# A change to a kernel

A Trainium2 kernel in raw Bass. Each change is traced through the code before it is run; then its result is given, and at the end why.

## The inputs

From the reference program:

~~~python
D_MODEL = 1024
BATCH = 1
SEQ = 1024
DEPTH = 2
GRID_W = 64
CTX_LEN = 256
EPS = 1e-6
NEG_INF = -1e30
HEAD_DIM = 64
N_Q_HEADS = (D_MODEL // 2) // HEAD_DIM
N_KV_HEADS = N_Q_HEADS // 4
Q_GROUP = N_Q_HEADS // N_KV_HEADS
WINDOW = 128
BLOCK = 128
ROPE_BASE = 10000.0
ATT_WIDTH = N_Q_HEADS * HEAD_DIM
KV_WIDTH = N_KV_HEADS * HEAD_DIM
GM_WIDTH = D_MODEL // 2
GM_GROUPS = 8
GM_GROUP_DIM = GM_WIDTH // GM_GROUPS
CHUNK = 128
Q_END = ATT_WIDTH
KV_END = Q_END + 2 * KV_WIDTH
IN_WIDTH = KV_END + 2 * GM_WIDTH
MIX_WIDTH = ATT_WIDTH + GM_WIDTH
POOL_SIZES = (2, 4, 8, 16)
POOL_GROUPS = len(POOL_SIZES)
POOL_GROUP_DIM = D_MODEL // POOL_GROUPS
D_FF_DENSE = 256 * ((8 * D_MODEL // 3 + 255) // 256)
N_EXPERTS = 8
TOP_K = 2
D_FF_EXPERT = 7 * D_MODEL // 2
N_EVEN = (DEPTH + 1) // 2
N_ODD = DEPTH // 2
kernel_name = "hybrid_window_gmlp_pool_moe_dit"
_drawn_inputs = setup_inputs
def setup_inputs(seed: int = 0) -> dict:
    key = jax.random.key(seed)
    ks = jax.random.split(key, 24)
    D = D_MODEL
    f32 = jnp.float32
    nrm = lambda k, shp, s: jax.random.normal(k, shp, f32) * s
    return {
        "x": nrm(ks[0], (BATCH, SEQ, D), 1.0),
        "c": nrm(ks[1], (BATCH, D), 1.0),
        "ctx": nrm(ks[2], (BATCH, CTX_LEN, D), 1.0),
        "c_ctx": nrm(ks[3], (D,), 1.0),
        "w_ada": nrm(ks[4], (DEPTH, D, 6 * D), D ** -0.5),
        "b_ada": nrm(ks[5], (DEPTH, 6 * D), 0.02),
        "w_in": nrm(ks[6], (N_EVEN, D, IN_WIDTH), D ** -0.5),
        "attn_sink": nrm(ks[7], (N_EVEN, N_Q_HEADS), 1.0),
        "gm_gain": 1.0 + nrm(ks[8], (N_EVEN, GM_WIDTH), 0.1),
        "gm_w_s": nrm(ks[9], (N_EVEN, GM_GROUPS, CHUNK, CHUNK), CHUNK ** -0.5),
        "gm_b_s": 1.0 + nrm(ks[10], (N_EVEN, GM_GROUPS, CHUNK), 0.1),
        "w_out": nrm(ks[11], (N_EVEN, MIX_WIDTH, D), MIX_WIDTH ** -0.5),
        "ffn_w_gate": nrm(ks[12], (N_EVEN, D, D_FF_DENSE), D ** -0.5),
        "ffn_w_up": nrm(ks[13], (N_EVEN, D, D_FF_DENSE), D ** -0.5),
        "ffn_w_down": nrm(ks[14], (N_EVEN, D_FF_DENSE, D), D_FF_DENSE ** -0.5),
        "pool_w": nrm(ks[15], (N_ODD, POOL_GROUPS, POOL_GROUP_DIM, POOL_GROUP_DIM), POOL_GROUP_DIM ** -0.5),
        "pool_scale": 1.0 + nrm(ks[16], (N_ODD, D), 0.1),
        "router_w": nrm(ks[17], (N_ODD, D, N_EXPERTS), D ** -0.5),
        "moe_w_gate": nrm(ks[18], (N_ODD, N_EXPERTS, D, D_FF_EXPERT), D ** -0.5),
        "moe_w_up": nrm(ks[19], (N_ODD, N_EXPERTS, D, D_FF_EXPERT), D ** -0.5),
        "moe_w_down": nrm(ks[20], (N_ODD, N_EXPERTS, D_FF_EXPERT, D), D_FF_EXPERT ** -0.5),
        "final_gain": 1.0 + nrm(ks[21], (D,), 0.1),
    }
def setup_inputs(seed=0):
    import zlib
    import numpy as np
    out = dict(_drawn_inputs(seed))
    spreads = {}
    factors = {'attn_sink': 31.127}
    for name, (base, spread) in spreads.items():
        noise = np.random.default_rng([zlib.crc32(name.encode()), seed]).standard_normal(out[name].shape)
        drawn = base * np.exp(spread * noise) if base else spread * noise
        out[name] = __import__('jax').numpy.asarray(drawn.astype(out[name].dtype))
    for name, factor in factors.items():
        out[name] = (out[name] * factor).astype(out[name].dtype)
    return out
~~~

## The kernel

This version passes the check below. Parts that the changes do not touch are left out, as marked.

~~~python
import itertools
from contextlib import ExitStack
import numpy as np
import concourse.bass as bass
from concourse import mybir
P = 128
D = 1024
SEQ = 1024
CTX_LEN = 256
DEPTH = 2
GRID_W = 64
EPS = 1e-6
NEG_INF = -1e30
HEAD = 64
Q_HEADS = D // 2 // HEAD
KV_WIDTH = Q_HEADS // 4 * HEAD
Q_END = Q_HEADS * HEAD
KV_END = Q_END + 2 * KV_WIDTH
# ... lines 19 to 31 left out
KD = D // P
TX = SEQ // P
TC = CTX_LEN // P
CHUNK_FF = 256
FB = CHUNK_FF // P
TOKENS = 512
# ... lines 38 to 66 left out
    out["band"] = np.stack([full[:, tile[i], tile[i]] for i in (0, 1, TX - 1)], 1)
# ... lines 68 to 82 left out
    def sem(name):
        used.append(nc.alloc_semaphore(f"{phase}_{name}"))
        return used[-1]
    ctx.callback(clear)
    return sem
def modulation_phase(nc, mod, dram, keep, first_load):
    F, R = mybir.dt.float32, mybir.dt.float32r
    ACT, ALU = mybir.ActivationFunctionType, mybir.AluOpType
    ctx = ExitStack()
    with ctx:
        def sb(n, s, d=F):
            return ctx.enter_context(nc.sbuf_tensor(f"mod_{n}", s, d))
# ... lines 95 to 99 left out
        sem = phase_semaphores(nc, ctx, "mod")
# ... lines 101 to 108 left out
        square = sb("square", [P, D])
# ... lines 110 to 121 left out
        squared, rooted, inverted, normed, eps_ok = (sem(n) for n in ("squared", "rooted", "inverted", "normed", "eps_ok"))
# ... lines 123 to 129 left out
        def _(sp):
# ... lines 131 to 134 left out
            def load_w(n):
# ... lines 136 to 138 left out
                sp.dma_start(b_sb[n % WBUF][:, :], mod["b_ada"][0, s].partition_broadcast(P)).then_inc(w_ld[n % WBUF], 16)
# ... lines 140 to 207 left out
        def _(act):
# ... lines 209 to 211 left out
            for g, (first, tiles, _) in enumerate(GROUPS):
                act.wait_ge(x_ld[g], 16)
                for t in range(first, first + tiles):
                    if t:
                        act.wait_ge(squared, t)
                    act.activation(square[:, :], x_sb[:, t, :], ACT.Square, accum_out=sums[:, t:t + 1]).then_inc(squared, 1)
                act.wait_ge(squared, first + tiles)
# ... lines 219 to 222 left out
            for first, tiles, col in GROUPS:
                w = tiles * P
                for k in range(KD):
# ... lines 226 to 232 left out
                    act.activation(keep["x_hi"][:, k, first * P:first * P + w], x_full[:, i % 2, 0:w], ACT.Copy)\
# ... lines 234 to 281 left out
        def _(pool):
            pool.wait_ge(keep["first_ld"], 16)
            for j in range(2):
                rows = slice(j * KD // 2, (j + 1) * KD // 2)
                pool.tensor_copy(keep["w_first_hi"][:, rows, :], keep["w_first_raw"][:, rows, :]).then_inc(w_rounded, 1)
                pool.wait_ge(w_rounded, j + 1)
# ... lines 288 to 294 stand in the diff
    with ctx:
        def sb(n, s, d=F):
            return ctx.enter_context(nc.sbuf_tensor(f"proj_{n}", s, d))
        def ps(n, s):
            bank = ctx.enter_context(nc.psum_tensor(f"proj_{n}_ps", [P, 512], F))
            if len(s) == 3:
                return bank[:, 0:s[1] * s[2]].rearrange("p (a b) -> p a b", a=s[1])
# ... lines 302 to 315 stand in the diff
        vec_ps = ps("vec", [P, 512])
        w_mod = [nc.alloc_sbuf_tensor_at(f"proj_w_mod{i}", [P, KD // 2, D], F, offset=keep["q_parts_at"] + i * (KD // 2) * D * 4)
                 for i in range(2)]
        mod_acc = [nc.alloc_sbuf_tensor_at(f"proj_mod_acc{i}", [P, D], F, offset=keep["k_parts_at"] + i * D * 4) for i in range(2)]
# ... lines 320 to 322 left out
        rounded, split, mm, turned, turned_out, ready, chain, squared = (
            sem(n) for n in ("rounded", "split", "mm", "turned", "turned_out", "ready", "chain", "squared"))
        left = {"dve": sem("left_dve"), "act": sem("left_act")}
# ... lines 326 to 338 left out
        def _(sp):
            rows = w_in.rearrange("a (k p) f -> p (a k) f", p=P)
            for i, piece in enumerate(PIECES):
                if i >= 2:
                    sp.wait_ge(mm, last_unit[i - 2] + 1)
                to, done = raw[i % 2], raw_ld[i % 2]
                at = {"q0": 0, "q1": W, "kv": Q_END, "u0": KV_END, "u1": KV_END + W, "v0": KV_END + 2 * W,
                      "v1": KV_END + 3 * W}[piece]
                if i > 1:
                    sp.dma_start(to[:, :, :], rows[:, :, at:at + W]).then_inc(done, 16)
# ... lines 349 to 354 stand in the diff
        def _(pe):
            def turn(u):
                if who[u] == "act":
                    return
# ... lines 359 to 377 left out
            for u, (i, t) in enumerate(UNITS):
# ... lines 379 to 382 left out
                if u >= BANKS:
                    pe.wait_ge(left[who[u - BANKS]], nth[u - BANKS])
                bank = out_ps[u % BANKS]
                here = slice(t * P, (t + 1) * P)
                for k in range(KD):
                    wh, wl = w_hi[i % 2][:, k, :], w_lo[i % 2][:, k, :]
# ... lines 389 to 398 left out
        def _(act):
            def round_piece(i):
# ... lines 401 to 406 left out
                act.activation(w_hi[i % 2][:, :, :], raw[i % 2][:, :, :], ACT.Copy).then_inc(rounded, 1)
            def copy_turned(u):
# ... lines 409 to 413 left out
                if piece == "kv" and t == 0:
                    act.wait_ge(vec_mm, PROJ_VECTORS)
                    act.activation(keep["vec_part"][:, :], vec_ps[0:VEC_ROWS, :], ACT.Copy).then_inc(vec_out, 1)
                if piece[0] == "q":
                    to = keep["q_parts"][:, 4 * int(piece[1]):4 * int(piece[1]) + 4, t * P:(t + 1) * P]
                    act.activation(to, turn_ps[i % 2][:, :, :], ACT.Copy, scale=float(HEAD) ** -0.5).then_inc(turned_out, 1)
# ... lines 420 to 423 left out
            for u, (i, t) in enumerate(UNITS):
# ... lines 425 to 430 left out
                if who[u] == "act":
# ... lines 432 to 434 left out
                    act.activation(to, out_ps[u % BANKS][:, :], ACT.Gelu_apprx_tanh).then_inc(left["act"], 1)
                    if PIECES[i][0] == "v":
                        act.wait_ge(left["act"], nth[u])
                        if gelus:
                            act.wait_ge(squared, gelus)
                        gelus += 1
                        act.activation(square[:, :], to, ACT.Square, accum_out=keep["v_sums"][:, t, half:half + 1])\
                           .then_inc(squared, 1)
# ... lines 443 to 445 left out
        def _(dve):
            chain_n = [0]
            def link(ins):
                chain_n[0] += 1
                ins.then_inc(chain, 1)
                dve.wait_ge(chain, chain_n[0])
# ... lines 452 to 455 left out
            def rotate(u, t, heads):
# ... lines 457 to 468 left out
                if heads == 4:
                    dve.sem_inc(left["dve"], 1)
# ... lines 471 to 486 left out
            for u, (i, t) in enumerate(UNITS):
# ... lines 488 to 513 left out
                dve.tensor_copy(keep["v"][:, t, :], out_ps[u % BANKS][:, P:2 * P]).then_inc(left["dve"], 1)
# ... lines 515 to 523 left out
        def _(pool):
# ... lines 525 to 527 left out
            for j in range(MOD_LOADS):
                layer, vec = REST_VECTORS[j // 2]
                if j >= 2:
                    pool.wait_ge(summed, (j - 1) * KD // 2)
                rows = slice(j % 2 * D // 2, (j % 2 + 1) * D // 2)
                pool.dma_start(w_mod[j % 2][:, :, :], w_ada[layer, rows, vec * D:(vec + 1) * D].rearrange("(k p) f -> p k f", p=P))\
# ... lines 534 to 540 stand in the diff
    with ctx:
        def sb(n, s, d=F):
            return ctx.enter_context(nc.sbuf_tensor(f"att_{n}", s, d))
        def ps(n, s):
            return ctx.enter_context(nc.psum_tensor(f"att_{n}_ps", s, F))
        sem = phase_semaphores(nc, ctx, "att")
        CTX = TC * P
        GROUP = Q_HEADS // (KV_WIDTH // HEAD)
        KEYS = 3 * P + CTX
        GM = D // 2
        def top_sb(n, s, d=F):
# ... lines 552 to 562 stand in the diff
        PROBS = 4
        prob = [sb(f"prob{i}", [P, KEYS]) for i in range(PROBS)]
        prob_t = [sb(f"prob_t{i}", [P, 3 + TC, GROUP, P]) for i in range(2)]
        NEAR = 512
        FAR = NEAR - CTX
# ... lines 568 to 574 stand in the diff
        v_made, v_rooted, v_rstd_ok = (sem(n) for n in ("v_made", "v_rooted", "v_rstd"))
        vec_ps, w_s_ps = score_ps[0][0:VEC_ROWS, 0:512], score_ps[1][:, :].rearrange("p (g t) -> p g t", g=GM_GROUPS)
        STEPS = [(n, h) for n in range(TX) for h in range(Q_HEADS)]
        VECTORS = REST_VECTORS[PROJ_VECTORS:]
        def band(n):
# ... lines 580 to 590 stand in the diff
                    sp.wait_ge(summed, (j - 1) * KD // 2)
                rows = slice(j % 2 * D // 2, (j % 2 + 1) * D // 2)
                sp.dma_start(w_mod[j % 2][:, :, :], w_ada[layer, rows, vec * D:(vec + 1) * D].rearrange("(k p) f -> p k f", p=P))\
                  .then_inc(w_mod_ld[j % 2], 16)
            def load_gating():
                sp.dma_start(w_s[:, :, :], gm["w_s"].rearrange("a g t s -> t (a g) s")).then_inc(w_s_ld, 16)
                sp.dma_start(gain[:, :], gm["gain"][0, :].partition_broadcast(P)).then_inc(gain_ld, 16)
                at = 0
                for layer, vectors in ((0, range(2, 6)), (1, range(6))):
                    rows = b_ada[layer, vectors[0] * D:(vectors[-1] + 1) * D].rearrange("(r d) -> r d", d=512)
                    sp.dma_start(vec_bias[at:at + 2 * len(vectors), :], rows).then_inc(vec_ld, 16)
                    at += 2 * len(vectors)
                sp.dma_start(keep["gm_bias"][:, :], gm["b_s"].rearrange("a g t -> t (a g)")).then_inc(keep["gm_bias_ld"], 16)
# ... lines 604 to 607 left out
            blocks = gm["w_out"].rearrange("a (k p) f -> p (a k) f", p=P)
            for b in range(W_OUT_BLOCKS):
                k = slice(b * W_OUT_ROWS, (b + 1) * W_OUT_ROWS)
                j = 2 * len(VECTORS) - 2 + b * W_OUT_ROWS // (KD // 2)
                sp.wait_ge(summed, (j + 1) * KD // 2)
                sp.dma_start(keep["w_out_raw"][:, k, :], blocks[:, k, :]).then_inc(keep["w_out_ld"][b], 16)
        @block.tensor
# ... lines 615 to 621 stand in the diff
                    pe.wait_ge(made, 2)
                if s >= 2:
                    pe.wait_ge(exp_ok, s - 1)
                q = keep["q_parts"][:, h, n * P:(n + 1) * P]
                for part in range(2):
                    k = keep["k_parts"][:, 2 * side + part, :]
                    pe.matmul(near, q, k[:, first:last], start=(part == 0), stop=False)
# ... lines 629 to 635 stand in the diff
                first, last, _ = band(n)
                pe.wait_ge(scaled, s + 1)
                if s:
                    pe.wait_ge(copied, s)
                for j in range((last - first + CTX) // P):
                    x = pe.transpose(turn_ps[:, FAR + j * P:FAR + (j + 1) * P], prob[s % PROBS][:, j * P:(j + 1) * P],
                                     keep["ident"][:, :])
                x.then_inc(turned, 1)
            def value(g, quarter):
                n, h = STEPS[g * GROUP]
                first, last, _ = band(n)
                side = h // (Q_HEADS // 2)
# ... lines 648 to 654 left out
                for m, odd in itertools.product(here, range(2)):
                    at, tile = tiles[m]
                    out = out_ps[g % 2][odd * HEAD:(odd + 1) * HEAD, 0:GROUP // 2 * P].rearrange("p (a q) -> p a q", q=P)
                    x = pe.matmul(out, keep["v"][:, tile, cols], prob_t[g % 2][:, at, odd:GROUP:2, :],
# ... lines 659 to 661 left out
            def add_vector(i):
                if i == 0:
                    pe.wait_ge(exp_ok, S - 1)
# ... lines 665 to 672 left out
            def turn_w_s(half):
                if half == 0:
                    pe.wait_ge(w_s_ld, 16)
                    pe.wait_ge(exp_ok, S)
# ... lines 677 to 692 left out
        def _(dve):
            chain_n = [0]
            def link(ins):
                chain_n[0] += 1
                ins.then_inc(chain, 1)
                dve.wait_ge(chain, chain_n[0])
            def maxima(s):
                n, h = STEPS[s]
                first, last, _ = band(n)
                dve.wait_ge(scored, s + 1)
                link(dve.reduce_max(top[:, h:h + 1], score_ps[s % 2][:, FAR:NEAR + last - first], AX.X))
                dve.tensor_scalar(minus[n % 2][:, h:h + 1], top[:, h:h + 1], sinks[:, h:h + 1], -1.0, ALU.max, ALU.mult)\
                   .then_inc(minus_ok, 1)
            def inverse_of(s):
                b = s % 3
                dve.wait_ge(exp_ok, s + 1)
# ... lines 709 to 728 left out
            def scale_v(t):
                if t == 0:
                    dve.wait_ge(v_rstd_ok, 1)
                    dve.wait_ge(gain_ld, 16)
                dve.scalar_tensor_tensor(keep["v_gm"][:, t, :], keep["v_gm"][:, t, :], v_rstd[:, t:t + 1], gain[:, :],
# ... lines 734 to 740 stand in the diff
            for s in range(S + 9):
                if s < S:
                    maxima(s)
# ... lines 744 to 755 left out
                if s == S + TX - 1:
                    dve.wait_ge(vec_mm, 1)
                    dve.wait_ge(vec_ld, 32)
# ... lines 759 to 767 stand in the diff
                n, h = STEPS[s]
                first, last, _ = band(n)
                b, less, keys = s % 3, minus[n % 2][:, h:h + 1], last - first + CTX
                act.wait_ge(minus_ok, s + 1)
                if s >= PROBS:
                    act.wait_ge(turned, s - PROBS + 1)
                act.activation(sink_exp[b][:, :], sinks[:, h:h + 1], ACT.Exp, bias=less)
                act.activation(prob[s % PROBS][:, 0:keys], score_ps[s % 2][:, FAR:FAR + keys], ACT.Exp, bias=less,
                               accum_out=sums[b][:, :]).then_inc(exp_ok, 1)
            def copy_turned(s):
                n, h = STEPS[s]
                first, last, _ = band(n)
# ... lines 780 to 783 left out
                act.activation(prob_t[g % 2][:, 0:keys // P, h, :],
                               turn_ps[:, FAR:FAR + keys].rearrange("p (a q) -> p a q", q=P), ACT.Copy).then_inc(copied, 1)
# ... lines 786 to 791 left out
            for half in range(2):
                act.wait_ge(w_turned, half + 1)
                act.activation(keep["w_s_t"][:, 4 * half:4 * half + 4, :], w_s_ps[:, 4 * half:4 * half + 4, :], ACT.Copy)
        @block.gpsimd
        def _(pool):
            for s, (n, h) in enumerate(STEPS):
                first, last, _ = band(n)
                row = prob[s % PROBS][:, 0:last - first + CTX]
                pool.wait_ge(inverse_ok, s + 1)
                pool.tensor_scalar(row, row, inverse[s % 3][:, 0:1], None, ALU.mult).then_inc(scaled, 1)
def mixer_output_phase(nc, gm, ffn_w, dram, keep):
    F, R = mybir.dt.float32, mybir.dt.float32r
    ACT, ALU = mybir.ActivationFunctionType, mybir.AluOpType
    ctx = ExitStack()
    with ctx:
        def sb(n, s, d=F):
            return ctx.enter_context(nc.sbuf_tensor(f"mix_{n}", s, d))
# ... lines 809 to 813 left out
        sem = phase_semaphores(nc, ctx, "mix")
        KB, BLOCKS = W_OUT_ROWS, W_OUT_BLOCKS
        w_raw = keep["w_out_raw"]
        assert nc.sbuf_base == keep["w_out_raw_at"]
        w_lo = sb("w_lo", [P, KD, D], R)
        w_hi = sb("w_hi", [P, KD, D], R)
        first = ctx.enter_context(nc.sbuf_tensor("mix_first", [VEC_ROWS, 2, P], F, side="right"))
        assert nc.sbuf_base == keep["gm_bias_at"]
# ... lines 822 to 824 left out
        eps, ssum, sroot, srstd = (
            ctx.enter_context(nc.sbuf_tensor(f"mix_{n}", [P, w], F, side="right"))
# ... lines 827 to 840 left out
        w_rounded, w_split, made, col_mm, gate_mm, col_ok, gate_ok, mod_st, eps_ok, mixed, gm_ok = (
            sem(n) for n in ("w_rounded", "w_split", "made", "col_mm", "gate_mm", "col_ok", "gate_ok", "mod_st", "eps_ok", "mixed", "gm_ok"))
        turned, cat_rounded, cat_split, y_mm, y_read, x_ok, squared, s_root, s_rstd, x_normed = (
            sem(n) for n in ("turned", "cat_rounded", "cat_split", "y_mm", "y_read", "x_ok", "squared", "s_root",
# ... lines 845 to 881 left out
        def _(pool):
            pool.memset(first[:, :, :], 0.0).then_inc(made, 1)
            pool.wait_ge(made, 1)
            pool.memset(first[0:1, 0, :], 1.0)
            pool.memset(first[0:2, 1, :], 1.0).then_inc(made, 1)
            pool.wait_ge(made, 2)
            pool.memset(first[0:1, 1, :], 0.0).then_inc(made, 1)
        @block.tensor
        def _(pe):
# ... lines 891 to 900 left out
            pe.wait_ge(made, 3)
# ... lines 902 to 973 left out
        def _(act):
            def round_w(b):
                k = slice(b * KB, (b + 1) * KB)
                act.wait_ge(w_ld[b], 16)
                act.activation(w_hi[:, k, :], w_raw[:, k, :], ACT.Copy).then_inc(w_rounded, 1)
# ... lines 979 to 988 left out
            def norm(t):
# ... lines 990 to 992 left out
                act.activation(x_norm[t], x_new[t % 2][:, :], ACT.Square, accum_out=ssum[:, t:t + 1]).then_inc(squared, 1)
                act.wait_ge(squared, t + 1)
                act.activation(sroot[:, t:t + 1], ssum[:, t:t + 1], ACT.Sqrt, scale=1.0 / D, bias=eps[:, 0:1]).then_inc(s_root, 1)
                act.wait_ge(s_rstd, t + 1)
                act.activation(x_norm[t], x_new[t % 2][:, :], ACT.Copy, scale=srstd[:, t:t + 1]).then_inc(x_normed, 1)
            def ready_tokens(k):
# ... lines 999 to 1004 left out
                act.activation(ffn_x[:, k, 0, :], ffn_x_raw[:, k, 1, :], ACT.Copy).then_inc(tok_rounded, 1)
            def round_first(side):
                act.wait_ge(keep["ffn_first_ld"], 32)
                act.wait_ge(turned, TX)
                act.activation(first_hi[:, :, side, :], first_raw[:, :, side, :], ACT.Copy).then_inc(first_rounded, 1)
# ... lines 1010 to 1012 left out
            for half in range(2):
                act.wait_ge(gate_mm, half + 1)
                act.activation(keep["gate0"][:, half * 512:(half + 1) * 512], gate_ps[half][:, :], ACT.Copy).then_inc(gate_ok, 1)
# ... lines 1016 to 1028 left out
        def _(dve):
            dve.memset(eps[:, :], EPS).then_inc(eps_ok, 1)
            def rest_w(b):
                k = slice(b * KB, (b + 1) * KB)
                dve.wait_ge(w_rounded, b + 1)
                dve.tensor_tensor(w_lo[:, k, :], w_raw[:, k, :], w_hi[:, k, :].bitcast(F), ALU.subtract).then_inc(w_split, 1)
# ... lines 1035 to 1105 left out
def pool_phase(nc, pool_scale, router_w, ident, dram, keep):
    F, R = mybir.dt.float32, mybir.dt.float32r
    ACT, ALU = mybir.ActivationFunctionType, mybir.AluOpType
    ctx = ExitStack()
    with ctx:
        def sb(n, s, d=F):
            return ctx.enter_context(nc.sbuf_tensor(f"pool_{n}", s, d))
# ... lines 1113 to 1117 left out
        sem = phase_semaphores(nc, ctx, "pool")
# ... lines 1119 to 1121 left out
        GD = D // G
        band, edge, weights, x_norm = (keep[n] for n in ("pool_band", "pool_edge", "pool_weights", "xn_rows"))
# ... lines 1124 to 1130 left out
        square = [sb(f"square{i}", [P, D])[:, :] for i in range(2)]
# ... lines 1132 to 1156 left out
        squared, rooted, ready = ([sem(f"{n}{i}") for i in range(2)] for n in ("squared", "rooted", "ready"))
# ... lines 1158 to 1162 left out
        chain, eps_ok, scaled_ok, h_ok, diffed, copied, y_mm, y_read, x_ok, normed = (
            sem(n) for n in ("chain", "eps_ok", "scaled_ok", "h_ok", "diffed", "copied", "y_mm", "y_read", "x_ok", "normed"))
        block = ctx.enter_context(nc.Block())
        @block.sync
        def _(sp):
            for t in (*range(READY, TX), *range(READY)):
                sp.dma_start(x[:, t, :], dram["x2"][t * P:(t + 1) * P, :]).then_inc(x_ld[t], 16)
                if t == READY:
                    for i, to in enumerate((shift, scale)):
                        sp.dma_start(to[:, :], dram["pool_mod"][i, :].partition_broadcast(P)).then_inc(mod_ld, 16)
            sp.dma_start(gate[:, :], dram["pool_mod"][2, :].partition_broadcast(P)).then_inc(out_ld, 16)
            sp.dma_start(scales[:, :], pool_scale[0, :].partition_broadcast(P)).then_inc(out_ld, 16)
# ... lines 1175 to 1180 left out
        def _(pe):
            def difference(t):
# ... lines 1183 to 1189 left out
                for g in range(G):
                    cols = slice(g * GD, (g + 1) * GD)
                    at = g * GD % 512
# ... lines 1193 to 1210 left out
            def project(t):
# ... lines 1212 to 1214 left out
                for g in range(G):
                    bank = y_ps[2 * (t % 2) + g * GD // 512]
                    at = g * GD % 512
# ... lines 1218 to 1260 left out
        def _(act):
            def sum_squares(which, t):
                i = which * TX + t
                n = t if which else t - READY
                if n:
                    act.wait_ge(squared[which], n)
                act.activation(square[which], x[:, t, :], ACT.Square, accum_out=sums[:, i:i + 1]).then_inc(squared[which], 1)
                act.wait_ge(squared[which], n + 1)
                act.activation(root[:, i:i + 1], sums[:, i:i + 1], ACT.Sqrt, scale=1.0 / D, bias=eps[:, 0:1]).then_inc(rooted[which], 1)
            def round_h(t):
                if t >= READY:
                    act.wait_ge(h_ok, t + 1 - READY)
                act.activation(h_hi[:, t, :], h[t % READY], ACT.Copy).then_inc(h_rounded, 1)
# ... lines 1274 to 1290 left out
            def round_tokens(i):
                act.wait_ge(tok_turned, i + 1)
                act.activation(token_part(0, i), token_ps[i % 3], ACT.Copy).then_inc(tok_rounded, 1)
            def norm(t):
# ... lines 1295 to 1297 left out
                act.activation(x_norm[:, t, :], x[:, t, :], ACT.Copy, scale=rstd[:, TX + t:TX + t + 1]).then_inc(normed, 1)
            round_h(0)
            act.activation(band_hi[:, :, :, :], band[:, :, :, :], ACT.Copy).then_inc(tables_ok, 1)
            round_h(1)
            act.activation(edge_hi[:, :, :, :], edge[:, :, :, :], ACT.Copy).then_inc(tables_ok, 1)
# ... lines 1303 to 1307 left out
            for t in range(TX):
# ... lines 1309 to 1317 left out
                if t == 5:
                    act.wait_ge(router_ok, 1)
                    act.activation(router_parts[:, :, 0:E], router_scaled[:, :, :], ACT.Copy).then_inc(router_rounded, 1)
# ... lines 1321 to 1422 left out
def routing_phase(nc, dram, keep):
    F, I = mybir.dt.float32, mybir.dt.int32
    ACT, ALU, AX = mybir.ActivationFunctionType, mybir.AluOpType, mybir.AxisListType
    ctx = ExitStack()
    with ctx:
        def sb(n, s, d=F):
            return ctx.enter_context(nc.sbuf_tensor(f"route_{n}", s, d))
# ... lines 1430 to 1434 left out
        sem = phase_semaphores(nc, ctx, "route")
        E = N_EXPERTS
        before = sb("before", [P, P])
# ... lines 1438 to 1476 left out
        ld, chain, exp_ok, either_ok, ranked, placed, listed, gap_ok = (
            sem(n) for n in ("ld", "chain", "exp_ok", "either_ok", "ranked", "placed", "listed", "gap_ok"))
# ... lines 1479 to 1617 left out
def output_phase(nc, keep, out):
    F, I = mybir.dt.float32, mybir.dt.int32
    ACT, ALU = mybir.ActivationFunctionType, mybir.AluOpType
    ctx = ExitStack()
    with ctx:
        def sb(n, s, d=F):
            return ctx.enter_context(nc.sbuf_tensor(f"out_{n}", s, d))
        sem = phase_semaphores(nc, ctx, "out")
        N = TILES_PASS
        gain = keep["out_gain"]
        square = [sb(f"square{i}", [P, D]) for i in range(2)]
        sums, root, rstd = (sb(n, [P, N]) for n in ("sums", "root", "rstd"))
        eps, warm = sb("eps", [P, 1]), sb("warm", [P, 1])
        eps_ok, squared, rooted, ready, done, summed, written = (
# ... lines 1632 to 1670 left out
def expert_mlp_phase(nc, name, shape, weights, columns, ident, rows_of, y_rows, table, aside=None, gate_row=None, results=None, y_out=None, x_rows=None, early=None, pooled=None, x2=None, pool_mod=None):
    F, R = mybir.dt.float32, mybir.dt.float32r
# ... lines 1673 to 1676 left out
    with ctx:
        def sb(n, s, d=F):
            return ctx.enter_context(nc.sbuf_tensor(f"{name}_{n}", s, d))
        def ps(n):
            return ctx.enter_context(nc.psum_tensor(f"{name}_{n}", [P, TOKENS], F))
        def in_place(n, s):
            raw = nc.alloc_sbuf_tensor_at(f"{name}_raw_{n}", s, F, offset=nc.sbuf_base)
            return sb(n, s, R), raw
        sem = phase_semaphores(nc, ctx, name)
# ... lines 1686 to 1734 left out
        def packed(db, width):
            at = db % 2 * (TOKENS // 2)
# ... lines 1737 to 2128 left out
        def _(act):
            act.sem_inc(silu_done, H0)
            act.sem_inc(y_left, O0)
            def round_up(n, par, raw, hi, loaded, rounded, freed, count):
                act.wait_ge(freed, count)
                act.wait_ge(loaded[par], (n - par) * 8 + 16)
                act.activation(hi[par][:, :, :], raw[par][:, :, :], ACT.Copy).then_inc(rounded, 1)
# ... lines 2136 to 2154 left out
            def round_hidden(p, c, par, f, width):
# ... lines 2156 to 2160 left out
                act.activation(h[par][:, f, 0, 0:width], h_full[:, f, 0:width], ACT.Copy).then_inc(h_rounded, 1)
            def ready_tokens(p):
                act.wait_ge(u_done, p * C * FB + U0)
                act.wait_ge(h_split, p * C * FB + H0)
                for k in range(KD):
# ... lines 2166 to 2170 left out
                    act.activation(x[:, k, 0, :], x_full[:, k % 2, :], ACT.Copy).then_inc(x_rounded, 1)
# ... lines 2172 to 2180 left out
            def pass_of_few(p, load_width):
                act.wait_ge(y_turned, p * KD + T0)
                act.dma_start(gate_all, gate_row.partition_broadcast(P)).then_inc(gate_loaded, 16)
# ... lines 2184 to 2269 left out
        def _(dve):
# ... lines 2271 to 2286 left out
            def rest(n, par, raw, hi, lo, rounded, split):
                dve.wait_ge(rounded, n + 1)
                dve.tensor_tensor(lo[par][:, :, :], raw[par][:, :, :], hi[par][:, :, :].bitcast(F), ALU.subtract).then_inc(split, 1)
# ... lines 2290 to 2475 left out
def backbone(nc, a, tables, out):
    F, R, I = mybir.dt.float32, mybir.dt.float32r, mybir.dt.int32
    dram = dict(tables)
    for name, shape, dtype in (("pool_mod", [4, D], F), ("x2", [SEQ, D], F), ("x3", [SEQ + TOKENS, D], F),
                               ("xn", [SEQ + TOKENS, D], F)):
        dram[name] = nc.dram_tensor(f"scratch_{name}", shape, dtype).ap()
    outer = ExitStack()
    with outer:
        outer.enter_context(nc.allow_non_contiguous_dma(reason="small vectors and tables, one number to a partition"))
        def sb(stack, n, s, d=F):
            return stack.enter_context(nc.sbuf_tensor(n, s, d))
        keep = {
            "ident": sb(outer, "ident", [P, P]),
            "ffn_cols": sb(outer, "ffn_cols", [P, 3, KD]),
            "moe_cols": sb(outer, "moe_cols", [P, 3, KD]),
            "weight": sb(outer, "weight", [P, TOP_K, TX]),
            "token_of": sb(outer, "token_of", [P, LISTED_TILES], I),
# ... lines 2493 to 2499 left out
        picked = outer.enter_context(nc.semaphore("picked"))
        gathered = outer.enter_context(nc.semaphore("gathered"))
        named = outer.enter_context(nc.semaphore("named"))
        keep["x_st"] = [outer.enter_context(nc.semaphore(f"x_st{i}")) for i in range(2)]
        keep["ffn_first_ld"] = outer.enter_context(nc.semaphore("ffn_first_ld"))
        right, right_short, left, tokens_side, tokens_ps = (ExitStack() for _ in range(5))
        with left:
            keep["attn_cols"] = left.enter_context(nc.sbuf_tensor("attn_cols", [P, 4, KD], F))
            keep["c_silu"] = left.enter_context(nc.sbuf_tensor("c_silu", [P, 2, KD], F))
            with right:
                with tokens_side:
                    for name in ("x_hi", "x_lo"):
                        keep[name] = tokens_side.enter_context(nc.sbuf_tensor(name, [P, KD, SEQ + CTX_LEN], R))
                    keep["w_first_raw"] = nc.alloc_sbuf_tensor_at("w_first_raw", [P, KD, CHUNK_FF], F, offset=nc.sbuf_base)
                    keep["w_first_lo"] = tokens_side.enter_context(nc.sbuf_tensor("w_first_lo", [P, KD, CHUNK_FF], R))
                    keep["w_first_hi"] = tokens_side.enter_context(nc.sbuf_tensor("w_first_hi", [P, KD, CHUNK_FF], R))
                    keep["w_second_raw"] = nc.alloc_sbuf_tensor_at("w_second_raw", [P, KD, CHUNK_FF], F, offset=nc.sbuf_base)
                    keep["w_second_lo"] = tokens_side.enter_context(nc.sbuf_tensor("w_second_lo", [P, KD, CHUNK_FF], R))
                    keep["first_ps"] = [tokens_side.enter_context(nc.psum_tensor(f"first{i}_ps", [P, 512], F)) for i in range(5)]
                    keep["first_ld"], keep["second_ld"] = (outer.enter_context(nc.semaphore(n)) for n in ("first_ld", "second_ld"))
                    def first_load(sp):
                        columns = a["w_in"].rearrange("a (k p) f -> p (a k) f", p=P)
                        sp.dma_start(keep["w_first_raw"][:, :, :], columns[:, :, KV_END:KV_END + CHUNK_FF])\
                          .then_inc(keep["first_ld"], 16)
                        sp.dma_start(keep["w_second_raw"][:, :, :], columns[:, :, KV_END + CHUNK_FF:KV_END + 2 * CHUNK_FF])\
                          .then_inc(keep["second_ld"], 16)
                    modulation_phase(nc, a, dram, keep, first_load)
                    for name, shape in (("v_gm", [P, TX, D // 2]), ("u", [P, TX, D // 2]), ("v_sums", [P, TX, 2]),
                                        ("pick", [P, 2 * VEC_ROWS - 1]), ("vec_part", [VEC_ROWS, 512])):
                        keep[name] = right.enter_context(nc.sbuf_tensor(name, shape, F, side="right"))
                        keep[f"{name}_at"] = nc.sbuf_top
                    for name, shape, dtype in (("q_parts", [P, Q_HEADS, SEQ], R), ("k_parts", [P, 4, SEQ + CTX_LEN], R),
# ... lines 2532 to 2538 stand in the diff
                keep["x_first_at"] = x_first_at
                keep["x_first"] = nc.alloc_sbuf_tensor_at("x_first", [P, TILES_PASS, D], F, offset=x_first_at)
                pool_tables = len(POOL_SIZES) * (3 * P + D // len(POOL_SIZES) // P * (D // len(POOL_SIZES))) * 4
                keep["ffn_x_at"] = x_first_at + TILES_PASS * D * 4 + pool_tables + FFN_X_FROM
                keep["ffn_x"] = nc.alloc_sbuf_tensor_at("ffn_x_early", [P, KD, 2, TOKENS], R, offset=keep["ffn_x_at"])
# ... lines 2544 to 2546 left out
                keep["ffn_first_lo"] = nc.alloc_sbuf_tensor_at("ffn_first_lo", [P, KD, 2, CHUNK_FF], R,
                                                               offset=keep["ffn_x_at"] + KD * 2 * TOKENS * 4)
                keep["ffn_first_hi"] = nc.alloc_sbuf_tensor_at("ffn_first_hi", [P, KD, 2, CHUNK_FF], R, offset=keep["u_at"])
                keep["w_out_ld"] = [left.enter_context(nc.semaphore(f"w_out_ld{b}")) for b in range(W_OUT_BLOCKS)]
                keep["gm_bias_ld"] = left.enter_context(nc.semaphore("gm_bias_ld"))
                gm = {"x": a["x"], "w_s": a["gm_w_s"], "b_s": a["gm_b_s"], "gain": a["gm_gain"], "w_out": a["w_out"]}
                with nc.sbuf_tensor("mod_sum", [P, len(REST_VECTORS) - PROJ_VECTORS, D], F) as keep["mod_sum"]:
                    keep["w_out_raw_at"] = nc.sbuf_base
                    keep["w_out_raw"] = nc.alloc_sbuf_tensor_at("w_out_raw", [P, KD, D], F, offset=nc.sbuf_base)
                    at = keep["gm_bias_at"] = nc.sbuf_base + 2 * KD * D * 4
                    for name, shape in (("gm_bias", [P, GM_GROUPS]), ("vec", [VEC_ROWS, 512]), ("w_s_t", [P, GM_GROUPS, P])):
                        keep[name], keep[f"{name}_at"] = nc.alloc_sbuf_tensor_at(name, shape, F, offset=at), at
# ... lines 2559 to 2565 stand in the diff
            return lambda p, t: y[bass.ds((p * TILES_PASS + t) * P, P), :]
        def token_tile(pool, p, t, to):
            return pool.dma_start(to, dram["xn"][(p * TILES_PASS + t) * P:(p * TILES_PASS + t + 1) * P, :])
        groups = len(POOL_SIZES)
        pooling, wide = ExitStack(), D // groups
        with pooling:
            keep["moe_rows_at"] = nc.sbuf_base
            keep["moe_rows"] = nc.alloc_sbuf_tensor_at("moe_rows", [P, TILES_PASS, D], F, offset=nc.sbuf_base)
            keep["dense_rows"] = sb(pooling, "dense_rows", [P, TILES_PASS, D])
            keep["pool_stored"] = pooling.enter_context(nc.semaphore("pool_stored"))
# ... lines 2576 to 2579 left out
            sb(pooling, "to_x_first", [P, (x_first_at - nc.sbuf_base) // 4])
# ... lines 2581 to 2584 left out
            tables_aside = (
                (keep["pool_band"][:, :, :, :], dram["band"].rearrange("g e s t -> s g e t")),
# ... lines 2587 to 2595 left out
            keep["pool_h_hi"] = nc.alloc_sbuf_tensor_at("pool_h_hi", [P, TX, D], R, offset=nc.sbuf_base)
# ... lines 2597 to 2607 left out
        class results:
# ... lines 2609 to 2622 left out
            def finish_rows(pool):
                ALU = mybir.AluOpType
                tiles, square, gain = keep["out_early"][:, 0:2, :], keep["out_early"][:, 2, :], keep["out_gain"]
# ... lines 2626 to 2637 left out
                pool.dma_start(gain[:, :], a["final_gain"].partition_broadcast(P)).then_inc(keep["gain_ld"], 16)
# ... lines 2639 to 2679 left out
        keep["out_ld"] = [outer.enter_context(nc.semaphore(f"out_ld{i}")) for i in range(2)]
        keep["out_st"] = [outer.enter_context(nc.semaphore(f"out_st{i}")) for i in range(2)]
        keep["gain_ld"], keep["out_chain"] = (outer.enter_context(nc.semaphore(n)) for n in ("gain_ld", "out_chain"))
# ... lines 2683 to 2704 left out
~~~

## The check

Each version is built for the chip and then run in the instruction-level simulator with its race detector on. The run must end, and the outputs must be finite and agree with the reference within bounds. A version can fail by a data race, a semaphore race, a deadlock, NaN or inf, wrong values, a read of memory that it has not written, or a refusal by the build. The simulator fills memory that was never written with NaN and refuses most reads of bytes that still belong to an earlier tile.

## Change 1, to the kernel above

~~~diff
--- before.py
+++ after.py
@@ -288,7 +288,7 @@
                 pool.tensor_tensor(keep["w_first_lo"][:, rows, :], keep["w_first_raw"][:, rows, :],
                                    keep["w_first_hi"][:, rows, :].bitcast(F), ALU.subtract).then_inc(w_split, 1)
             pool.wait_ge(unit_mm, FIRST_UNITS)
-def projection_phase(nc, w_in, w_ada, dram, keep):
+def projection_phase(nc, w_in, w_ada, sink, dram, keep):
     F, R = mybir.dt.float32, mybir.dt.float32r
     ACT, ALU = mybir.ActivationFunctionType, mybir.AluOpType
     ctx = ExitStack()
@@ -302,14 +302,18 @@
             return bank[:, 0:s[1]]
         sem = phase_semaphores(nc, ctx, "proj")
         W = 256
-        w_hi = [keep["w_first_hi"], sb("w_hi1", [P, KD, W], R)]
-        w_lo, raw = (keep["w_first_lo"], keep["w_second_lo"]), (keep["w_first_raw"], keep["w_second_raw"])
         cos = sb("cos", [P, TX, HEAD])
         sin = sb("sin", [P, TX, HEAD])
         with_cos = sb("with_cos", [P, W])
         with_sin = sb("with_sin", [P, W])
+        sb("to_mask", [P, Q_HEADS])
+        keep["att_early_at"] = nc.sbuf_base
+        square = sb("square", [P, W])
+        keep["att_mask"], keep["att_sinks"] = square, sb("sinks", [P, Q_HEADS])
+        keep["att_early_end"] = nc.sbuf_base
+        w_hi = [keep["w_first_hi"], sb("w_hi1", [P, KD, W], R)]
+        w_lo, raw = (keep["w_first_lo"], keep["w_second_lo"]), (keep["w_first_raw"], keep["w_second_raw"])
         roped = [sb(f"roped{i}", [P, 2 * W], R) for i in range(2)]
-        square = sb("square", [P, W])
         out_ps = [bank[:, 0:W] for bank in keep["first_ps"]]
         BANKS = len(out_ps)
         turn_ps = [ps(f"turn{i}", [P, 4, P]) for i in range(2)]
@@ -349,6 +353,10 @@
                 if i == 0:
                     sp.dma_start(cos[:, :, :], dram["cos"].rearrange("(t p) f -> p t f", p=P)).then_inc(tab_ld, 16)
                     sp.dma_start(sin[:, :, :], dram["sin"].rearrange("(t p) f -> p t f", p=P)).then_inc(tab_ld, 16)
+            sp.wait_ge(squared, 2 * TX)
+            sp.dma_start(keep["att_mask"][:, :].rearrange("p (b k) -> p b k", k=P),
+                         dram["mask"].rearrange("p (b k) -> p b k", k=P)[:, 0:3:2, :]).then_inc(keep["att_ld"], 16)
+            sp.dma_start(keep["att_sinks"][:, :], sink[0, :].partition_broadcast(P)).then_inc(keep["att_ld"], 16)
         def loads(i):
             return 16 * (i // 2)
         @block.tensor
@@ -534,7 +542,7 @@
                     .then_inc(w_mod_ld[j % 2], 16)
             pool.wait_ge(vec_out, 1)
             pool.wait_ge(turned_out, len(turns))
-def attention_phase(nc, sink, w_ada, b_ada, gm, dram, keep):
+def attention_phase(nc, w_ada, b_ada, gm, dram, keep):
     F, R = mybir.dt.float32, mybir.dt.float32r
     ACT, ALU, AX = mybir.ActivationFunctionType, mybir.AluOpType, mybir.AxisListType
     ctx = ExitStack()
@@ -552,11 +560,11 @@
             return ctx.enter_context(nc.sbuf_tensor(f"att_{n}", s, d, side="right"))
         assert nc.sbuf_base == keep["w_out_raw_at"], (nc.sbuf_base, keep["w_out_raw_at"])
         w_mod = [sb(f"w_mod{i}", [P, KD // 2, D]) for i in range(2)]
-        mask_r, ident_r = top_sb("mask_r", [P, 3 * P], R), top_sb("ident_r", [P, P], R)
+        mask_r, ident_r = top_sb("mask_r", [P, 2, P], R), top_sb("ident_r", [P, P], R)
         w_s, gain, vec_bias = top_sb("w_s", [P, GM_GROUPS, P]), top_sb("gain", [P, GM]), top_sb("vec_bias", [VEC_ROWS, 512])
         eps, v_sum, v_root, v_rstd = (top_sb(n, [P, w]) for n, w in (("eps", 1), ("v_sum", TX), ("v_root", TX), ("v_rstd", TX)))
         w_mod_ld, summed = [sem(f"w_mod_ld{i}") for i in range(2)], sem("summed")
-        sinks = sb("sinks", [P, Q_HEADS])
+        sinks = keep["att_sinks"]
         top = sb("top", [P, Q_HEADS])
         minus = [sb(f"minus{i}", [P, Q_HEADS]) for i in range(2)]
         sink_exp, sums, total, inverse = ([sb(f"{n}{i}", [P, 1]) for i in range(3)] for n in ("sink_exp", "sums", "total", "inverse"))
@@ -568,7 +576,7 @@
         score_ps = [ps(f"score{i}", [P, 1024]) for i in range(2)]
         turn_ps = ps("turn", [P, 1024])
         out_ps = [ps(f"out{i}", [P, 512]) for i in range(2)]
-        ld, made, scored, chain, minus_ok, exp_ok = (sem(n) for n in ("ld", "made", "scored", "chain", "minus", "exp"))
+        made, scored, chain, minus_ok, exp_ok = (sem(n) for n in ("made", "scored", "chain", "minus", "exp"))
         turned, copied, valued, scaled, inverse_ok, written = (
             sem(n) for n in ("turned", "copied", "valued", "scaled", "inverse_ok", "written"))
         w_s_ld, gain_ld, vec_ld, vec_mm, w_turned = (sem(n) for n in ("w_s_ld", "gain_ld", "vec_ld", "vec_mm", "w_turned"))
@@ -580,11 +588,10 @@
             first, last = max(0, n - 1) * P, min(TX, n + 2) * P
             return first, last, first - (n - 1) * P
         assert nc.sbuf_base <= keep["gm_bias_at"] and keep["gm_small_end"] <= nc.sbuf_top, (nc.sbuf_base, nc.sbuf_top, keep["gm_bias_at"], keep["gm_small_end"])
+        assert max(nc.sbuf_base, keep["gm_small_end"]) <= keep["att_early_at"] and keep["att_early_end"] <= nc.sbuf_top
         block = ctx.enter_context(nc.Block())
         @block.sync
         def _(sp):
-            sp.dma_start(prob[0][:, 0:3 * P], dram["mask"]).then_inc(ld, 16)
-            sp.dma_start(sinks[:, :], sink[0, :].partition_broadcast(P)).then_inc(ld, 16)
             def load_mod(j):
                 layer, vec = VECTORS[j // 2]
                 if j >= 2:
@@ -615,7 +622,7 @@
         def _(pe):
             def score(s):
                 n, h = STEPS[s]
-                first, last, at = band(n)
+                first, last, _ = band(n)
                 side = h // GROUP
                 near, far = score_ps[s % 2][:, NEAR:NEAR + last - first], score_ps[s % 2][:, FAR:NEAR]
                 if s == 0:
@@ -629,7 +636,7 @@
                     pe.matmul(far, q, k[:, TX * P:TX * P + CTX], start=(part == 0), stop=(part == 1))
                 blocks = slice(1 if first == n * P else 0, (last - first) // P, 2)
                 masked = near.rearrange("p (b k) -> p b k", k=P)[:, blocks, :]
-                mask = mask_r[:, at:at + last - first].rearrange("p (b k) -> p b k", k=P)[:, blocks, :]
+                mask = mask_r[:, 1 if n == 0 else 0:1 if n == TX - 1 else 2, :]
                 pe.matmul(masked, ident_r[:, :], mask, start=False, stop=True).then_inc(scored, 1)
             def turn(s):
                 n, h = STEPS[s]
@@ -734,7 +741,7 @@
                                          ALU.mult, ALU.mult)
             dve.memset(eps[:, :], EPS).then_inc(v_made, 1)
             dve.tensor_tensor(v_sum[:, :], keep["v_sums"][:, :, 0], keep["v_sums"][:, :, 1], ALU.add).then_inc(v_made, 1)
-            dve.wait_ge(ld, 32)
+            dve.wait_ge(keep["att_ld"], 32)
             S = len(STEPS)
             SHARES = len(VECTORS) * KD
             LEAD = 4
@@ -759,9 +766,9 @@
                     dve.tensor_tensor(keep["vec"][:, :], vec_ps, vec_bias[:, :], ALU.add)
         @block.scalar
         def _(act):
-            act.wait_ge(ld, 32)
+            act.wait_ge(keep["att_ld"], 32)
             act.activation(ident_r[:, :], keep["ident"][:, :], ACT.Copy).then_inc(made, 1)
-            act.activation(mask_r[:, :], prob[0][:, 0:3 * P], ACT.Copy).then_inc(made, 1)
+            act.activation(mask_r[:, :, :], keep["att_mask"][:, :].rearrange("p (b k) -> p b k", k=P), ACT.Copy).then_inc(made, 1)
             act.wait_ge(v_made, 2)
             act.activation(v_root[:, :], v_sum[:, :], ACT.Sqrt, scale=1.0 / GM, bias=eps[:, 0:1]).then_inc(v_rooted, 1)
             def exps(s):
@@ -2532,7 +2539,8 @@
                                                ("v", [P, TX + TC, KV_WIDTH], F)):
                         keep[name] = right_short.enter_context(nc.sbuf_tensor(name, shape, dtype, side="right"))
                         keep[f"{name}_at"] = nc.sbuf_top
-                    projection_phase(nc, a["w_in"], a["w_ada"], dram, keep)
+                    keep["att_ld"] = left.enter_context(nc.semaphore("att_ld"))
+                    projection_phase(nc, a["w_in"], a["w_ada"], a["attn_sink"], dram, keep)
                 keep["gate0"] = left.enter_context(nc.sbuf_tensor("gate0", [P, D], F))
                 keep["att"] = left.enter_context(nc.sbuf_tensor("att", [P, Q_HEADS // 2, SEQ], F))
                 x_first_at = nc.sbuf_base
@@ -2559,7 +2567,7 @@
                         at += int(np.prod(shape[1:])) * 4
                     keep["gm_small_end"] = at
                     with right_short:
-                        attention_phase(nc, a["attn_sink"], a["w_ada"], a["b_ada"], gm, dram, keep)
+                        attention_phase(nc, a["w_ada"], a["b_ada"], gm, dram, keep)
                     keep["ffn_first_ps"] = [tokens_ps.enter_context(nc.psum_tensor(f"ffn_first_{n}", [P, 512], F)) for n in "gu"]
                     mixer_output_phase(nc, gm, (a["ffn_w_gate"], a["ffn_w_up"]), dram, keep)
         def tile_rows(y):
~~~

### Trace

1. The diff, in order.
   - `projection_phase` gains `sink`; `attention_phase` loses it. Both call sites change.
   - Projection allocations: `w_hi`/`w_lo`/`raw` move below `with_sin`. New are `to_mask` [P, 8] and `sinks` [P, 8]. `square` [P, 256] moves up and is also named `att_mask`. `att_early_at`/`att_early_end` bracket square plus sinks.
   - Projection sync queue: `wait_ge(squared, 2 * TX)`, then two loads, each adding 16 to `att_ld`.
   - Attention: `mask_r` goes from [P, 384] to [P, 2, 128], `sinks` becomes the early tensor, semaphore `ld` goes, and a new assert and both old loads' removal follow.
   - `score` indexes `mask_r` by n; vector and scalar queues wait on `att_ld`; the mask copy reads `att_mask`.
   - `att_ld` is allocated on `left`.

2. Signatures and names. The calls pass `a["w_in"], a["w_ada"], a["attn_sink"], dram, keep` and `a["w_ada"], a["b_ada"], gm, dram, keep`, matching both definitions. `W = 256` stands above the first use of `W`, and `Q_HEADS` is global. `att_ld` exists before `projection_phase` runs.

3. Mask indexing. Does each n pick the blocks it picked before?
   - n = 0: first 0, last 256, old `at` 128, so the slice held global blocks 1 and 2; `blocks = slice(1, 2, 2)` took global block 2. New: `mask_r[:, 1:2, :]`, and index 1 was loaded from block 2 by `[:, 0:3:2, :]`.
   - n = 3: first 256, last 640, `at` 0; `slice(0, 3, 2)` took blocks 0 and 2. New: `0:2`.
   - n = 7: first 768, last 1024, `at` 0; `slice(0, 2, 2)` took block 0. New: `0:1`.
   The shapes match `masked` at 1, 2 and 1 blocks. Values agree.

4. The mask load. The destination `att_mask` is 256 columns, seen as b = 2, k = 128; the source is 384 columns, b = 3, cut to blocks 0 and 2. Both sides are [128, 2, 128] float32, with 512-byte runs and partitions in dim 0. The copy into `mask_r` is [P, 2, 128] on both sides, from SBUF to SBUF on ScalarE. All legal.

5. Can the mask load land while `square` is still scratch? The only printed writer is the v branch: `act.activation(square[:, :], to, ACT.Square, ...).then_inc(squared, 1)`. It writes `v_sums[:, t, half]`, 8 tiles by 2 halves. Each Square needs its Gelu on ScalarE, since no other printed engine evaluates that function, so 16 increments come, and 2 * TX = 16. The Trainium skill's page on PSUM states that engine-attached updates fire on instruction completion. At 16 the last Square has finished writing. Before each later Square the queue also waits on `squared` at the running `gelus` count, so the writes are serial. Closed by `sp.wait_ge(squared, 2 * TX)`.

6. Does that wait hang anything? It stands after the loop over `PIECES`, so every weight load has been issued, and no other load in that function follows except the two new ones. The Squares depend on earlier loads and on matmuls, none on `att_ld`. No cycle.

7. Semaphore lifetime. `squared` is a projection semaphore that `clear` resets when the context unwinds. The block, entered later, ends first, with the sync queue's wait inside it. `att_ld` lives on `left`, is not in `phase_semaphores`, and gets exactly 16 + 16. Waiting for 32 requires both loads complete; the skill's DMA page says only the full 16 of each means its data landed. No intermediate value is used. A load still in flight when the projection ends is thus covered in attention.

8. Readers in attention. `att_mask`: the scalar queue, after `wait_ge(keep["att_ld"], 32)`. `sinks`: `exps` on that same queue, and `maxima` on the vector queue after its own wait, which precedes the loop over s. The tensor queue reaches `mask_r` after `wait_ge(made, 2)`. Removing the load into `prob[0]` takes a writer away and leaves `exps(0)` as its first writer; the copy and its wait went together.

9. Do the early bytes survive into attention? The handles outlive their context, so overlap decides. Let B be the base before `attn_cols`. Projection left side: 192 for attn_cols and c_silu, 81920 for x_hi and x_lo, 24576 for three weight buffers, 6144 for the four tables, 32 for `to_mask`: `att_early_at` = B + 112864. Its end is 1024 + 32 higher, B + 113920.
   Attention: 192 + 4096 + 16384, then `mod_sum` of m vectors at 4096, then 65536 to `gm_bias_at`, plus 32 + 2048 + 4096. `gm_small_end` = B + 92384 + 4096m. At m = 5 this is B + 112864, exactly equal. `PROJ_VECTORS` is on a line left out, but the 32-byte `to_mask` fits m = 5 to the byte, and the assert uses `<=`.

10. Attention's own left tensors: w_mod 32768, prob 10240, prob_t 20480, sum 63488 plus small ones, below 65536; the old assert holds with 32 bytes fewer. `w_out_raw` loads end at 32768 past its base. Neither reaches the early bytes.

11. Right side against `att_early_end`. Above q/k/v sit about 93400 bytes in both phases. Attention adds 1024 + 512 + 4096 + 2048 + 2048 + 128 = 9856, with `mask_r` now 512 smaller. Projection's left end is B + 112832 + 1024 + 8192 + 4096 + 64 = B + 126208. If projection fits, the top in attention is at least B + 116352, above B + 113920. Projection itself grows by only 64 bytes. `mod_acc` and `w_mod` there use the right-hand addresses, which do not move.

12. Moving `w_hi1` and `roped` shifts addresses only; each keeps its size, and the printed lines name them by handle. Between the phases `gate0`, `att` and `mod_sum` lie below B + 41152 at m = 5, so their writes miss the kept bytes. Mixer buffers reuse that space only in a later phase, after the attention block's reads.

13. Weighing. No fault follows from the printed lines. The riskiest new access is the mask load into live scratch `square`, closed by the wait for 16 Squares; next is keeping the bytes across the phase change, closed by the new assert, which is met with equality under m = 5. The remaining doubt is that unseen constant and 64 bytes of growth in projection. The forecast is a pass.

Verdict before the run: it passes the check (chance of passing: 87 in 100).

### Result

The version passed the check. It also gave the right result on a Trainium2 chip.

## Why change 1 passed

A near version failed with a data race:

~~~text
RaceCondition: Single-core race (core 0)
WRITE(gm_bias_2943) without proper synchronization with prior op READ(proj_square) which is Activation instruction #145, but this WRITE is only synchronized with Activation instructions through #143. The current op is SDMA packets on HWDGE queue of SP (qSPDynamicHW) engines 0,1,2,3,4,5,6,7,8,9,10,11,12,13,14,15 (#31 on engine 0).
Prior Instruction I-4749 : ACT Activation out=[dt.float32r@att_mask_r_set:[[256, 128], [1, 256]]] in=[dt.float32@proj_square_set:[[256, 128], [1, 256]], 0, 1, 0] func=ActivationFunctionType.Copy  update:S[att_made]++1
[cut]
~~~

From that version to this one:

~~~diff
--- before.py
+++ after.py
@@ -303,4 +303,9 @@
         sem = phase_semaphores(nc, ctx, "proj")
         W = 256
+        cos = sb("cos", [P, TX, HEAD])
+        sin = sb("sin", [P, TX, HEAD])
+        with_cos = sb("with_cos", [P, W])
+        with_sin = sb("with_sin", [P, W])
+        sb("to_mask", [P, Q_HEADS])
         keep["att_early_at"] = nc.sbuf_base
         square = sb("square", [P, W])
@@ -309,8 +314,4 @@
         w_hi = [keep["w_first_hi"], sb("w_hi1", [P, KD, W], R)]
         w_lo, raw = (keep["w_first_lo"], keep["w_second_lo"]), (keep["w_first_raw"], keep["w_second_raw"])
-        cos = sb("cos", [P, TX, HEAD])
-        sin = sb("sin", [P, TX, HEAD])
-        with_cos = sb("with_cos", [P, W])
-        with_sin = sb("with_sin", [P, W])
         roped = [sb(f"roped{i}", [P, 2 * W], R) for i in range(2)]
         out_ps = [bank[:, 0:W] for bank in keep["first_ps"]]
@@ -588,5 +589,5 @@
             return first, last, first - (n - 1) * P
         assert nc.sbuf_base <= keep["gm_bias_at"] and keep["gm_small_end"] <= nc.sbuf_top, (nc.sbuf_base, nc.sbuf_top, keep["gm_bias_at"], keep["gm_small_end"])
-        assert nc.sbuf_base <= keep["att_early_at"] and keep["att_early_end"] <= nc.sbuf_top
+        assert max(nc.sbuf_base, keep["gm_small_end"]) <= keep["att_early_at"] and keep["att_early_end"] <= nc.sbuf_top
         block = ctx.enter_context(nc.Block())
         @block.sync
~~~

The riskiest point is where the early mask lands. `square`/`att_mask` outlives the projection phase, while attention writes `gm_bias`, `vec` and `w_s_t` at fixed offsets.

With five `mod_sum` vectors, `gm_bias_at` is B + 192 + 4096 + 16384 + 20480 + 65536 = B + 106688, and `gm_small_end` is 32 + 2048 + 4096 later, at B + 112864. Here the four tables (2048 + 2048 + 1024 + 1024 = 6144) and `sb("to_mask", [P, Q_HEADS])` (32) stand first, so `att_early_at` is also B + 112864: disjoint, met with equality.

In the near version `att_early_at` was taken before the tables, at 192 + 81920 + 24576 = B + 106688, exactly `gm_bias_at`. Its assert held `att_early_at` only against `nc.sbuf_base`, which `alloc_sbuf_tensor_at` tensors do not move. So the `load_gating` DMA into `gm_bias` hit the bytes that `act.activation(mask_r...)` reads. The message names that pair: WRITE `gm_bias` on the SP queue against READ `proj_square` by the ACT copy, synchronized only through #143 while the read is #145. The rule, that nothing ordered the two accesses, comes from the message; the overlap comes from the code. The new assert, with `max(nc.sbuf_base, keep["gm_small_end"])`, rejects that placement.

The other risk, loading over live scratch, closes with `sp.wait_ge(squared, 2 * TX)`.

The trace in hindsight. The forecast was right. Step 9 decided it, by testing the kept bytes against `gm_small_end`; step 5 closed the write into live scratch. In step 11 the 93400 bytes include `q_parts`, `k_parts` and `v` themselves, so "Above q/k/v" is loosely worded there.

Step 9 rested on `PROJ_VECTORS`, which is left out, and took m = 5 from an exact fit. The near run settles it: its `square` spanned B + 106688 to B + 107712, and `gm_bias_at` is B + 86208 + 4096m, so m = 4 gives B + 102592 and m = 6 gives B + 110784; of whole numbers only m = 5 overlaps. Step 11 left open whether 64 more bytes fit in projection; the build settles that. Step 5's count of 16 leaned on an unprinted `who`; the finished run supports it.

To carry over. When a load is moved into an earlier phase and its buffer is read after that phase's allocations end, compare its byte range with every fixed-offset tensor of the later phase, not only with the allocator's base.
